# A change to a kernel

A Trainium2 kernel in Tile. Each change is traced through the code before it is run; then its result is given, and at the end why.

## The inputs

From the reference program:

~~~python
D_MODEL = 1024
BATCH = 1
SEQ = 256
DEPTH = 2
CTX_LEN = 256
GRID_W = 64
N_MIXERS = 4
Q_BLOCK = 128
ROPE_THETA = 10000.0
NORM_EPS = 1e-6
N_MOD = 9
D_FF = 2816
NEG_INF = -1e30
DA_QK_DIM = 64
DA_HEADS = D_MODEL // (2 * DA_QK_DIM)
DA_V_DIM = 2 * DA_QK_DIM
DA_QKV = 2 * DA_HEADS * 2 * DA_QK_DIM + DA_HEADS * DA_V_DIM
GA_HEAD_DIM = 128
GA_HEADS = D_MODEL // GA_HEAD_DIM
GA_KV_HEADS = 2
MLA_HEADS = 16
MLA_Q_RANK = 256
MLA_KV_RANK = 128
MLA_NOPE_DIM = 64
MLA_ROPE_DIM = 32
MLA_V_DIM = 64
SWA_HEAD_DIM = 64
SWA_HEADS = D_MODEL // SWA_HEAD_DIM
SWA_KV_HEADS = 2
WINDOW = 128
BAND = Q_BLOCK + 2 * WINDOW
DEPTH_2 = 1
HEAD_DIM = 64
DSA_GROUPS = ((128, 1), (512, 4), (2048, 16))
DSA_HEADS_PER_GROUP = 4
DSA_HEADS = DSA_HEADS_PER_GROUP * len(DSA_GROUPS)
MOBA_HEADS = 8
MOBA_BLOCK = 256
MOBA_TOPK = 3
MOBA_Q_CHUNK = 64
D_FF_2 = ((8 * D_MODEL // 3 + 127) // 128) * 128
DSA_WIDTH = DSA_HEADS * HEAD_DIM
MOBA_WIDTH = MOBA_HEADS * HEAD_DIM
EPS = 1e-6
NEG = -1e30
def setup_inputs(seed=0):
    out = dict(first_inputs(seed))
    for name, value in second_inputs(seed + 1).items():
        if name != "x":
            out[name + "_2"] = value
    return out
def setup_inputs(seed=0):
    import zlib
    import numpy as np
    out = dict(_drawn_inputs(seed))
    spreads = {}
    factors = {'da_subln': 4.321,
     'ga_q_norm': 8.0,
     'ga_k_norm': 8.0,
     'norm_ffn1_2': 8.0,
     'norm_mix_2': 8.0,
     'norm_ffn2_2': 23.447,
     'norm_final_2': 8.123}
    for name, (base, spread) in spreads.items():
        noise = np.random.default_rng([zlib.crc32(name.encode()), seed]).standard_normal(out[name].shape)
        drawn = base * np.exp(spread * noise) if base else spread * noise
        out[name] = __import__('jax').numpy.asarray(drawn.astype(out[name].dtype))
    for name, factor in factors.items():
        out[name] = (out[name] * factor).astype(out[name].dtype)
    return out
~~~

## The kernel

This version passes the check below. Parts that the changes do not touch are left out, as marked.

~~~python
from contextlib import ExitStack
import concourse.bass as bass
import concourse.tile as tile
from concourse import mybir
from concourse._compat import with_exitstack
F32 = mybir.dt.float32
F32R = mybir.dt.float32r
AF = mybir.ActivationFunctionType
ALU = mybir.AluOpType
AX = mybir.AxisListType
P = 128
D = 1024
KB = D // P
S = 256
DFF = 2816
NJ = DFF // P
EPS = 1e-6
GA_SCALE = 128.0 ** -0.5
N_RAW = 5
N_WS = 8
N_SCR = 6
N_ARENA = 34
class Split:
    def __init__(self, pool, tag, name, nblk, width):
        self.width = width
        self.kpu = 1024 // width
        n = -(-nblk // self.kpu)
        self.hi = [pool.tile([P, self.kpu, width], F32R, tag=tag, name=f"{name}_h{i}") for i in range(n)]
        self.lo = [pool.tile([P, self.kpu, width], F32R, tag=tag, name=f"{name}_l{i}") for i in range(n)]
    def at(self, which, k, c0=0, c1=None):
        u = (self.hi if which == 0 else self.lo)[k // self.kpu]
        return u[:, k % self.kpu, c0:(self.width if c1 is None else c1)]
# ... lines 33 to 35 left out
    def __init__(self):
        self.todo = []
    def add(self, due, fn):
        self.todo.append((due, len(self.todo), fn))
    def steps(self, due, steps):
        for dt, fn in steps:
            self.add(due + dt, fn)
    def issue(self):
        for _, _, fn in sorted(self.todo, key=lambda x: x[:2]):
            fn()
class Kern:
    def __init__(self, ctx, tc, a):
# ... lines 48 to 50 left out
        ep = lambda **kw: ctx.enter_context(tc.tile_pool(**kw))
# ... lines 52 to 57 left out
        self.psp = ep(name="psp", bufs=8, space=bass.MemoryType.PSUM)
        self.dp = ep(name="dp", bufs=1, space=bass.MemoryType.DRAM)
        self.n = 0
    def nm(self, s):
        self.n += 1
        return f"{s}{self.n}"
    def ps(self):
        return self.psp.tile([P, 512], F32, tag="ps", name=self.nm("ps"))
    def unit(self, shape, dt=F32):
        return self.ar.tile(shape, dt, tag="u", name=self.nm("u"))
    def scr(self, shape):
        return self.scrp.tile(shape, F32, tag="scr", name=self.nm("scr"))
    def small(self, n):
        return self.sm.tile([P, n], F32, tag=f"sm{n}", name=self.nm("sm"))
    def asplit(self, nblk, width):
        return Split(self.ar, "u", self.nm("s"), nblk, width)
    def split(self, hi, lo, src):
        self.nc.scalar.activation(hi, src, AF.Copy)
        self.nc.vector.tensor_tensor(lo, src, hi.bitcast(F32), ALU.subtract)
    def split_scaled(self, hi, lo, src, scale):
        self.nc.scalar.activation(hi, src, AF.Copy, scale=scale)
        self.nc.vector.scalar_tensor_tensor(lo, src, scale, hi.bitcast(F32), ALU.mult, ALU.subtract)
    def mm3(self, out, lhi, llo, rhi, rlo, start, stop):
        mm = self.nc.tensor.matmul
        mm(out, lhi, rhi, start=start, stop=False)
        mm(out, lhi, rlo, start=False, stop=False)
        mm(out, llo, rhi, start=False, stop=stop)
    def wdma(self, src, shape):
        raw = self.rawp.tile(shape, F32, tag="raw", name=self.nm("raw"))
        self.nc.sync.dma_start(raw, src)
        return raw
    def wsplit(self, raw, arena=False):
        shape = raw.shape
        if arena:
            hi, lo = self.unit(shape, F32R), self.unit(shape, F32R)
        else:
            hi = self.wsp.tile(shape, F32R, tag="ws", name=self.nm("wh"))
            lo = self.wsp.tile(shape, F32R, tag="ws", name=self.nm("wl"))
        self.split(hi, lo, raw)
        return hi, lo
    def wload(self, src, shape, arena=False):
        return self.wsplit(self.wdma(src, shape), arena)
    def wdma256(self, w, c0):
        return [
            self.wdma(w[512 * x:512 * x + 512, c0:c0 + 256].rearrange("(k p) c -> p k c", p=P), [P, 4, 256])
            for x in range(2)
        ]
    def wcols(self, w, c0, nk=KB):
        return self.wload(w[:, c0:c0 + P].rearrange("(k p) c -> p k c", p=P), [P, nk, P])
    def wrows(self, w, k, arena=False):
        return self.wload(w[k * P:(k + 1) * P, :], [P, D], arena)
    def wpair(self, w, kp, c0, n=512):
        return self.wload(
            w[kp * 256:(kp + 1) * 256, c0:c0 + n].rearrange("(k p) c -> p k c", p=P), [P, 2, n]
        )
    def setup(self):
        nc, a, cp = self.nc, self.a, self.cp
        self.ident = cp.tile([P, P], F32, name="ident")
        nc.sync.dma_start(self.ident, a["k_ident"])
        self.junk = cp.tile([P, 512], mybir.dt.bfloat16, name="junk")
        self.mhalf = cp.tile([P, 1], F32, name="mhalf")
        nc.vector.memset(self.mhalf, -0.5)
        cc = cp.tile([16, P], F32, name="cc")
        nc.sync.dma_start(cc[0:8, :], a["c"].rearrange("b (k p) -> (b k) p", p=P))
        nc.sync.dma_start(cc[8:16, :], a["c_ctx"].rearrange("(k p) -> k p", p=P))
        pt = self.ps()
        nc.tensor.transpose(pt[:, 0:16], cc, self.ident[0:16, 0:16])
        self.sc = cp.tile([P, KB, 32], F32, name="sc")
        nc.vector.memset(self.sc, 0.0)
        nc.scalar.activation(
            self.sc[:, :, 0:2], pt[:, 0:16].rearrange("p (s k) -> p k s", s=2), AF.Silu
        )
        self.adab = [self.cols(a["ada_b"][0].rearrange("(k p) -> k p", p=P), 72, "adab0")]
        self.ng = self.cols(a["norm_g"].rearrange("l n (k p) -> (l n k) p", p=P), 96, "ng")
        self.mods = [cp.tile([P, 72, 2], F32, name=f"mods{i}") for i in range(2)]
        self.amod = [cp.tile([P, 3, 2, KB], F32, name=f"amod{i}") for i in range(2)]
        self.gmod = [cp.tile([P, 3, 2, KB], F32, name=f"gmod{i}") for i in range(2)]
        self.sel = cp.tile([P, 2, 2], F32, name="sel")
        iv = self.ident.rearrange("p (h q r) -> p h q r", h=2, q=2)
        nc.vector.tensor_tensor(self.sel, iv[:, 0, :, 0:2], iv[:, 1, :, 0:2], ALU.add)
    def setup_late(self):
        nc, a, cp = self.nc, self.a, self.cp
        self.adab.append(self.cols(a["ada_b"][1].rearrange("(k p) -> k p", p=P), 72, "adab1"))
        n2 = cp.tile([24, P], F32, name="n2")
        for i, nme in enumerate(("norm_ffn1_2", "norm_mix_2", "norm_ffn2_2")):
            nc.scalar.dma_start(n2[8 * i:8 * i + 8, :], a[nme].rearrange("b (k p) -> (b k) p", p=P))
        self.n2 = self.cols(None, 24, "n2c", rows=n2)
    def cols(self, src, n, name, rows=None):
        nc = self.nc
        if rows is None:
            rows = self.scr([n, P])
            nc.scalar.dma_start(rows, src)
        pt = self.ps()
        nc.tensor.transpose(pt[:, 0:n], rows, self.ident[0:n, 0:n])
        t = self.cp.tile([P, n], F32, name=name)
        nc.vector.tensor_copy(t, pt[:, 0:n])
        return t
    def ada_group(self, i, gi):
        nc = self.nc
        w = self.a["ada_w"][i]
        ng = 4 if gi < 4 else 2
        pm = self.ps()
        for k in range(KB):
            for h in range(ng // 2):
                raw = self.rawp.tile([P, D], F32, tag="raw", name=self.nm("ada"))
                c0 = gi * 2048 + h * 1024
                nc.sync.dma_start(raw, w[k * P:(k + 1) * P, c0:c0 + 1024])
                for q in range(2):
                    g = 2 * h + q
                    nc.tensor.matmul(
                        pm[32 * g:32 * g + 32, :], self.sc[:, k, :], raw[:, q * 512:(q + 1) * 512],
                        start=k == 0, stop=k == KB - 1,
                    )
            yield
        np_ = 32 * ng
        ms = self.scr([P, 512])
        nc.scalar.activation(ms[0:np_, :], pm[0:np_, :], AF.Copy)
        yield
        pt = self.ps().rearrange("p (b c) -> p b c", c=P)
        for b in range(4):
            nc.tensor.transpose(pt[:, b, 0:np_], ms[0:np_, b * P:(b + 1) * P], self.ident[0:np_, 0:np_])
        c0 = 16 * gi
        n = 4 * ng
        for s in range(2):
            nc.vector.tensor_tensor(
                self.mods[i][:, c0:c0 + n, s].rearrange("p (g b) -> p g b", b=4),
                pt[:, :, 0:np_].rearrange("p b (g s) -> p g b s", s=32)[:, :, :, s],
                self.adab[i][:, c0:c0 + n].rearrange("p (g b) -> p g b", b=4),
                ALU.add,
            )
        for j in range(3):
            if 3 * j + 1 in (2 * gi, 2 * gi + 1):
                self.mod_a(i, j)
            if 3 * j + 2 in (2 * gi, 2 * gi + 1):
                self.mod_g(i, j)
    def fill(self, n=1):
        while n and self.pending:
            if next(self.pending[0], self) is self:
                self.pending.pop(0)
            else:
                n -= 1
    def mod_a(self, i, j):
        for s in range(2):
            m = 3 * j + 1
            self.nc.vector.scalar_tensor_tensor(
                self.amod[i][:, j, s, :], self.mods[i][:, m * 8:m * 8 + 8, s], 1.0,
                self.ng[:, (6 * i + 2 * j) * 8:(6 * i + 2 * j) * 8 + 8], ALU.add, ALU.mult,
            )
    def mod_g(self, i, j):
        for s in range(2):
            m = 3 * j + 2
            self.nc.vector.scalar_tensor_tensor(
                self.gmod[i][:, j, s, :], self.mods[i][:, m * 8:m * 8 + 8, s],
                1.0 if j == 1 else 0.5,
                self.ng[:, (6 * i + 2 * j + 1) * 8:(6 * i + 2 * j + 1) * 8 + 8], ALU.mult, ALU.mult,
            )
    def bcast_rows(self, col):
        nc = self.nc
        g = self.unit([P, D])
        for h in range(2):
            pt = self.ps()
            for b in range(4):
                k = 4 * h + b
                nc.tensor.transpose(
                    pt[:, b * P:(b + 1) * P], col[:, k:k + 1].to_broadcast([P, P]), self.ident
                )
            nc.scalar.activation(g[:, h * 512:(h + 1) * 512], pt, AF.Copy)
        return g
    def half_squares(self, src, ss):
        self.nc.scalar.activation(self.junk, src, AF.Square, scale=1.0 / 32, accum_out=ss)
    def rstd(self, ss):
        nc = self.nc
        v, r = self.small(1), self.small(1)
        nc.vector.scalar_tensor_tensor(v, ss[:, 0:1], EPS, ss[:, 1:2], ALU.add, ALU.add)
        nc.gpsimd.tensor_tensor(r, v, self.mhalf, ALU.pow)
        return r
    def rstd_of(self, ss, n, width):
        nc = self.nc
        v = self.small(width)
        nc.vector.tensor_scalar(v, ss, 1.0 / n, EPS, ALU.mult, ALU.add)
        r = self.small(width)
        nc.gpsimd.tensor_tensor(r, v, self.mhalf[:, 0:1].to_broadcast([P, width]), ALU.pow)
        return r
    def gated(self, h, y, g, half):
        nc = self.nc
        st = Rec()
        st.yg = []
        def products(k):
            if k == 0:
                st.ss = self.small(2)
            t = self.scr([P, 512])
            nc.vector.tensor_tensor(t, y[k], g[:, k * 512:(k + 1) * 512], ALU.mult)
            self.half_squares(y[k], st.ss[:, k:k + 1])
            st.yg.append(t)
        def stat():
            st.r = self.rstd(st.ss)
        def add():
            for k in range(2):
                sl = slice(k * 512, (k + 1) * 512)
                nc.vector.scalar_tensor_tensor(h[:, sl], st.yg[k], st.r, h[:, sl], ALU.mult, ALU.add)
        return [(-half, lambda: products(0)), (0.0, lambda: products(1)), (0.8, stat), (1.6, add)], 2.4, 0.6
    def plain(self, h, y, half, w=0.5):
        def add(k):
            sl = slice(k * 512, (k + 1) * 512)
            self.nc.vector.scalar_tensor_tensor(h[:, sl], y[k], w, h[:, sl], ALU.mult, ALU.add)
        return [(-half, lambda: add(0)), (0.0, lambda: add(1))], 0.2, half
    def begin(self, lT, nk, nt, w, tail):
        c = Rec()
        c.lT, c.nk, c.nt, c.w, c.tail = lT, nk, nt, w, tail
        c.y = [None] * nt
        c.ws = {}
        c.done = set()
        return c
    def load_rows(self, c, ks, arena=False):
        for kk in ks:
            c.ws[kk] = self.wrows(c.w, kk, arena)
    def piece(self, c, t, ks, halves=(0, 1)):
        if c.y[t] is None:
            c.y[t] = [self.ps(), self.ps()]
        for hf in halves:
            sl = slice(hf * 512, (hf + 1) * 512)
            for k in ks:
                hi, lo = c.ws[k]
                self.mm3(c.y[t][hf], c.lT.at(0, k, t * P, (t + 1) * P), c.lT.at(1, k, t * P, (t + 1) * P),
                         hi[:, sl], lo[:, sl], k == 0, k == c.nk - 1)
                c.done.add((t, k))
    def contract(self, c, residual, nxt):
        nk, nt, tail = c.nk, c.nt, c.tail
        for k0 in range(0, nk - tail, 2):
            if k0 not in c.ws:
                self.load_rows(c, (k0, k0 + 1))
            for t in range(nt):
                if (t, k0) not in c.done:
                    self.piece(c, t, (k0, k0 + 1))
        ks = range(nk - tail, nk)
        self.load_rows(c, ks, arena=True)
        o = Order()
        step = 0.216 * 6 * tail
        for t in range(nt):
            for hf in range(2):
                o.add(step * (t + hf / 2), lambda t=t, hf=hf: self.piece(c, t, ks, (hf,)))
        done = []
        for t in range(nt):
            steps, took, half = residual(t, c.y[t], step / 2)
            o.steps(step * (t + 1) + 0.2, steps)
            done.append((step * (t + 1) + 0.2 + took, half))
        nxt.enter(o, done, step * nt)
        o.issue()
    def to_features(self, out_hi, out_lo, src, nb, scale=1.0):
        pt = self.ps().rearrange("p (b t) -> p b t", t=P)
        for b in range(nb):
            self.nc.tensor.transpose(pt[:, b, :], src[:, b * P:(b + 1) * P], self.ident)
        self.split_scaled(out_hi, out_lo, pt[:, 0:nb, :], scale)
    def transposed_probs(self, pT, p, t, nk):
        pt = self.ps().rearrange("p (b t) -> p b t", t=P)
        for b in range(nk):
            self.nc.tensor.transpose(pt[:, b, :], p[:, b * P:(b + 1) * P], self.ident)
        sl = slice(t * P, (t + 1) * P)
        self.split(pT[0][:, 0:nk, sl], pT[1][:, 0:nk, sl], pt[:, 0:nk, :])
    def pipeline(self, items, stages, lags):
        for step in range(len(items) + max(x for x in lags if x is not None)):
            for fn, lag in zip(stages, lags):
                if lag is None:
                    fn(step)
                elif 0 <= step - lag < len(items):
                    fn(items[step - lag])
class Phase:
    T = S
    def __init__(self, k):
        self.k = k
        self.nc = k.nc
        self.a = k.a
        self.nt = self.T // P
    def scale(self, s):
        raise NotImplementedError
    def bias(self, s):
        return None
    def stats(self, t, half=0.0):
        k, h = self.k, self.h[t]
        st = Rec()
        def squares(hf):
            if hf == 0:
                st.ss = k.small(2)
            k.half_squares(h[:, hf * 512:(hf + 1) * 512], st.ss[:, hf:hf + 1])
        def rstd():
            st.r = k.rstd(st.ss)
        def rows():
            self.xn[t] = k.unit([P, D])
            for hf in range(2):
                sl = slice(hf * 512, (hf + 1) * 512)
                self.nc.vector.tensor_scalar(self.xn[t][:, sl], h[:, sl], st.r, None, ALU.mult)
        return [(-half, lambda: squares(0)), (0.0, lambda: squares(1)), (0.8, rstd), (1.5, rows)], 2.2
    def turn(self, tiles, blocks):
        nc, k = self.nc, self.k
        w = P * len(tiles)
        s = tiles[0] // 2
        pt = k.ps()[:, 0:len(blocks) * w].rearrange("p (b t) -> p b t", t=w)
        for q, b in enumerate(blocks):
            for x, t in enumerate(tiles):
                nc.tensor.transpose(pt[:, q, x * P:(x + 1) * P], self.xn[t][:, b * P:(b + 1) * P], k.ident)
        A, B = self.scale(s), self.bias(s)
        c0 = tiles[0] * P
        for q, b in enumerate(blocks):
            hi, lo = self.xT.at(0, b, c0, c0 + w), self.xT.at(1, b, c0, c0 + w)
            if B is None:
                k.split_scaled(hi, lo, pt[:, q, :], A[:, b:b + 1])
            else:
                f = k.scr([P, w])
                nc.scalar.activation(f, pt[:, q, :], AF.Identity, scale=A[:, b:b + 1], bias=B[:, b:b + 1])
                nc.vector.tensor_copy(hi, f)
                nc.vector.tensor_tensor(lo, f, hi.bitcast(F32), ALU.subtract)
    def enter(self, o, done, t_end):
        self.xT = self.k.asplit(KB, self.T)
        self.xn = [None] * self.nt
        ready = []
        for t in range(self.nt):
            steps, took = self.stats(t, done[t][1])
            o.steps(done[t][0], steps)
            ready.append(done[t][0] + took)
        self.ready = ready
        if self.T == 512:
            for s in range(2):
                for kk in range(4):
                    o.add(ready[2 * s + 1] + 0.9 * kk,
                          lambda s=s, kk=kk: self.turn((2 * s, 2 * s + 1), (2 * kk, 2 * kk + 1)))
        else:
            for t in range(2):
                for kk in range(2):
                    o.add(ready[t] + 0.9 * kk, lambda t=t, kk=kk: self.turn((t,), range(4 * kk, 4 * kk + 4)))
        self.lead(o, t_end)
    def lead(self, o, t_end):
        pass
    def columns(self, p, w, t0, t1):
        hi, lo = w
        for b in range(KB):
            self.k.mm3(p[:, t0:t1], hi[:, b, :], lo[:, b, :],
                       self.xT.at(0, b, t0, t1), self.xT.at(1, b, t0, t1), b == 0, b == KB - 1)
    def tokens(self, pp, w, kp, tiles, n=512):
        hi, lo = w
        for t in tiles:
            for q in range(2):
                b = 2 * kp + q
                self.k.mm3(pp[t][:, 0:n], self.xT.at(0, b, t * P, (t + 1) * P), self.xT.at(1, b, t * P, (t + 1) * P),
                           hi[:, q, :], lo[:, q, :], b == 0, b == KB - 1)
class Modulated(Phase):
    def __init__(self, k, i, j):
        self.i, self.j = i, j
        super().__init__(k)
    def scale(self, s):
        return self.k.amod[self.i][:, self.j, s, :]
    def bias(self, s):
        m = 3 * self.j
        return self.k.mods[self.i][:, m * 8:m * 8 + 8, s]
    def gates(self):
        self.g = [self.k.bcast_rows(self.k.gmod[self.i][:, self.j, s, :]) for s in range(self.nout // 2)]
    def residual(self, t, y, half):
        return self.k.gated(self.h[t], y, self.g[t // 2], half)
class Ffn:
    def next_pair(self, q, jp):
        k = self.k
        w, c0 = (self.wg, self.wu)[q]
        self.w[q] = [k.wsplit(x) for x in k.wdma256(w, c0 + jp * 256)]
        self.p[q] = [k.ps(), k.ps()]
    def lead(self, o, t_end):
        if self.T == S:
            return self.lead_tokens(o, t_end)
        k = self.k
        self.begun = S
        self.w = [None, None]
        self.p = [[None, None] for _ in range(2)]
        def dma(q):
            if q == 0:
                self.raw = [None, None]
            w, c0 = (self.wg, self.wu)[q]
            self.raw[q] = k.wdma256(w, c0)
        def split(q):
            self.w[q] = [k.wsplit(x) for x in self.raw[q]]
            self.p[q] = [k.ps(), k.ps()]
        for q in range(2):
            o.add(t_end - 10 + q, lambda q=q: dma(q))
            o.add(t_end - 5 + 4 * q, lambda q=q: split(q))
            for c in range(2):
                o.add(t_end + 5.2 * q + 2.6 * c, lambda q=q, c=c: self.half(q, c, 0, S))
    def lead_tokens(self, o, t_end):
        k = self.k
        self.w, self.p = [None, None], [[None, None] for _ in range(2)]
        self.tw, raw, self.tok = {}, {}, {}
        parts = [(0, 0), (0, 1), (1, 0)]
        def dma(jp, q):
            w, c0 = (self.wg, self.wu)[q]
            raw[jp, q] = k.wdma256(w, c0 + jp * 256)
        def split(jp, q):
            self.tw[jp, q] = [k.wsplit(x, arena=jp > 0) for x in raw[jp, q]]
        for n, (jp, q) in enumerate(parts):
            o.add(t_end - 15 + 2.6 * n, lambda jp=jp, q=q: dma(jp, q))
            o.add(t_end - 14 + 2.6 * n, lambda jp=jp, q=q: split(jp, q))
            for t in range(2):
                at = (t_end, self.ready[1] + 1.9)[t]
                o.add(at + 2.6 * n, lambda jp=jp, q=q, t=t: self.token_half(jp, q, t))
    def token_half(self, jp, q, t):
        if q == 0:
            self.tok[jp, t] = self.k.ps()
        p = self.tok[jp, t][:, 256 * q:256 * q + 256]
        for b in range(KB):
            hi, lo = self.tw[jp, q][b // 4]
            self.k.mm3(p, self.xT.at(0, b, t * P, (t + 1) * P), self.xT.at(1, b, t * P, (t + 1) * P),
                       hi[:, b % 4, :], lo[:, b % 4, :], b == 0, b == KB - 1)
    def token_post(self, jp, t):
        k, nc = self.k, self.nc
        p = self.tok[jp, t]
        sg, hf = k.scr([P, 256]), k.scr([P, 256])
        nc.scalar.activation(sg, p[:, 0:256], AF.Silu)
        nc.vector.tensor_tensor(hf, sg, p[:, 256:512], ALU.mult)
        def turn():
            u, b0, sl = 2 * jp // 4, 2 * jp % 4, slice(t * P, (t + 1) * P)
            k.to_features(self.hT.hi[u][:, b0:b0 + 2, sl], self.hT.lo[u][:, b0:b0 + 2, sl], hf, 2)
        return turn
    def half(self, q, c, t0, t1):
        p = self.p[q][c]
        for b in range(KB):
            hi, lo = self.w[q][b // 4]
            cc = slice(c * P, (c + 1) * P)
            self.k.mm3(p[:, t0:t1], hi[:, b % 4, cc], lo[:, b % 4, cc],
                       self.xT.at(0, b, t0, t1), self.xT.at(1, b, t0, t1), b == 0, b == KB - 1)
    def post(self, j, pg, pu):
        k, T = self.k, self.T
        sg = k.scr([P, T])
        self.nc.scalar.activation(sg, pg[:, 0:T], AF.Silu)
        hf = k.scr([P, T])
        self.nc.vector.tensor_tensor(hf, sg, pu[:, 0:T], ALU.mult)
        k.split(self.hT.at(0, j), self.hT.at(1, j), hf)
    def body(self, nxt):
        k, T = self.k, self.T
        self.hT = k.asplit(NJ, T)
        first = 0
        late = []
        if T == S:
            first = 2
            self.begun = 0
            (w, c0) = self.wu
            self.tw[1, 1] = [k.wsplit(x) for x in k.wdma256(w, c0 + 256)]
            self.next_pair(0, first)
            for t in range(2):
                late.append(self.token_post(0, t))
            self.token_half(1, 1, 0)
            late.pop(0)()
            self.token_half(1, 1, 1)
            late.pop(0)()
            self.next_pair(1, first)
            for t in range(2):
                late.append(self.token_post(1, t))
        for jp in range(first, NJ // 2):
            t0 = self.begun if jp == 0 else 0
            for q in range(2):
                p = self.p[q]
                for c in range(2):
                    if t0 < T:
                        self.half(q, c, t0, T)
                    if jp:
                        k.fill(self.fills)
                    if late:
                        late.pop(0)()
                    if q:
                        self.post(2 * jp + c, pg[c], p[c])
                pg = p
                if jp + 1 < NJ // 2:
                    self.next_pair(q, jp + 1)
        nxt.h = self.h
        if self.gates:
            self.gates()
        k.contract(k.begin(self.hT, NJ, self.nt, self.wd, 4 if self.nt == 4 else 6), self.residual, nxt)
class ModFfn(Ffn, Modulated):
    fills = 0
    def __init__(self, k, i, j, T):
        self.T = T
        super().__init__(k, i, j)
        self.nout = self.nt
        w = self.a["ffn_w_in"][i, j // 2]
        self.wg, self.wu, self.wd = (w, 0), (w, DFF), self.a["ffn_w_out"][i, j // 2]
class FirstFfn(ModFfn):
    fills = 1
    def start(self):
        nc, k, a = self.nc, self.k, self.a
        self.begun = self.T
        self.xT = k.asplit(KB, self.T)
        self.xn = [None] * 4
        self.p = [[k.ps() for _ in range(2)] for _ in range(2)]
        self.w = [[None, None], [None, None]]
        self.h = [k.unit([P, D]) for _ in range(4)]
        for t in range(4):
            nc.sync.dma_start(self.h[t], (a["x"] if t < 2 else a["ctx"])[0, (t % 2) * P:(t % 2 + 1) * P, :])
        mod = []
        w = [None, None]
        def dma_mod(b):
            mod.append([
                k.wdma(a["ada_w"][0, :, q * D + b * P:q * D + (b + 1) * P].rearrange("(k p) c -> p k c", p=P),
                       [P, KB, P]) for q in range(2)])
        def dma_w(x):
            w[x] = [k.wdma(src[512 * x:512 * x + 512, c0:c0 + 256].rearrange("(k p) c -> p k c", p=P), [P, 4, 256])
                    for src, c0 in (self.wg, self.wu)]
        def split_w(x):
            for q in range(2):
                self.w[q][x] = k.wsplit(w[x][q])
        def mod_products(b):
            pm = k.ps()
            for kk in range(KB):
                for q in range(2):
                    g = 32 * (2 * (kk % 2) + q)
                    nc.tensor.matmul(pm[g:g + 32, 0:P], k.sc[:, kk, :], mod[b][q][:, kk, :],
                                     start=kk < 2, stop=kk >= KB - 2)
            ms = k.scr([P, P])
            nc.scalar.activation(ms, pm[:, 0:P], AF.Copy)
            return pm, ms
        def mod_columns(b, pm, ms):
            pc = pm[:, 256:260].rearrange("p (q s) -> p q s", q=2)
            nc.tensor.matmul(pc, ms, k.sel, start=True, stop=True)
            mv = k.mods[0].rearrange("p (m k) s -> p m k s", k=KB)[:, 0:2, b, :]
            bv = k.adab[0].rearrange("p (m k) -> p m k", k=KB)[:, 0:2, b:b + 1]
            nc.vector.tensor_tensor(mv, pc, bv.to_broadcast([P, 2, 2]), ALU.add)
            nc.vector.scalar_tensor_tensor(k.amod[0][:, 0, :, b], k.mods[0][:, KB + b, :], 1.0,
                                           k.ng[:, b:b + 1].to_broadcast([P, 2]), ALU.add, ALU.mult)
        def turn_in(b):
            pt = k.ps()
            for t in range(4):
                nc.tensor.transpose(pt[:, t * P:(t + 1) * P], self.xn[t][:, b * P:(b + 1) * P], k.ident)
            return pt
        def modulate(b, pt):
            f = k.scr([P, self.T])
            for s in range(2):
                sl = slice(s * S, (s + 1) * S)
                nc.scalar.activation(f[:, sl], pt[:, sl], AF.Identity,
                                     scale=self.scale(s)[:, b:b + 1], bias=self.bias(s)[:, b:b + 1])
            hi, lo = self.xT.at(0, b), self.xT.at(1, b)
            nc.vector.tensor_copy(hi, f)
            nc.vector.tensor_tensor(lo, f, hi.bitcast(F32), ALU.subtract)
        def products(b, q):
            for c in range(2):
                hi, lo = self.w[q][b // 4]
                cc = slice(c * P, (c + 1) * P)
                k.mm3(self.p[q][c], hi[:, b % 4, cc], lo[:, b % 4, cc], self.xT.at(0, b), self.xT.at(1, b),
                      b == 0, b == KB - 1)
        dma_mod(0)
        dma_w(0)
        for b in range(1, 4):
            dma_mod(b)
        o = Order()
        for t in range(4):
            steps, took = self.stats(t)
            o.steps(1.46 * t, steps)
        o.issue()
        pt = None
        for b in range(KB + 1):
            if b < KB:
                pm, ms = mod_products(b)
                nt = turn_in(b)
            if b == 0:
                split_w(0)
            if b:
                products(b - 1, 0)
            if b < KB:
                mod_columns(b, pm, ms)
                modulate(b, nt)
            if b == 2:
                dma_w(1)
            if b == 4:
                split_w(1)
            if 2 <= b < 6:
                dma_mod(b + 2)
            if b:
                products(b - 1, 1)
class PlainFfn(Ffn, Phase):
    fills = 0
    def __init__(self, k, n, wg, wu, wd):
        super().__init__(k)
        self.n = n
        self.wg, self.wu, self.wd = (wg, 0), (wu, 0), wd
    def scale(self, s):
        return self.k.n2[:, 8 * self.n:8 * self.n + 8]
    gates = None
    def residual(self, t, y, half):
        return self.k.plain(self.h[t], y, half)
class DiffAttention(Modulated):
    T = 512
    nout = 4
    def block(self, part, h, r):
        r.part, r.h = part, h
        r.w = self.k.wcols(self.w, part * 1024 + h * P)
        r.p = self.k.ps()
    def lead(self, o, t_end):
        self.w = self.a["da_w_in"][0]
        self.setup(o, t_end)
        self.started = []
        for n, (h, part) in enumerate(((0, 0), (0, 1), (1, 0), (1, 1))):
            r = Rec()
            self.started.append(r)
            o.add(t_end - 8 + 2.6 * n, lambda r=r, h=h, part=part: self.block(part, h, r))
            o.add(t_end + 2.6 * n, lambda r=r: self.columns(r.p, r.w, 0, S))
    def setup(self, o, t_end):
        nc, k, a = self.nc, self.k, self.a
        def consts():
# ... lines 658 to 665 left out
            self.nlam = k.cp.tile([P, 1], F32, name="nlam")
# ... lines 667 to 669 left out
            self.sub = k.cp.tile([P, 1], F32, name="subln")
            nc.sync.dma_start(self.sub, a["da_subln"].rearrange("b d -> d b"))
            nc.vector.tensor_scalar(self.sub, self.sub, 1.0 - lam_init, None, ALU.mult)
            self.onesc = k.cp.tile([P, 1], F32, name="onesc")
# ... lines 674 to 677 left out
    def rope_in(self, r):
        nc, k = self.nc, self.k
        r.dst = k.unit([P, 2, 512], F32R)
        r.x = k.scr([P, S])
        nc.scalar.activation(r.x, r.p[:, 0:S], AF.Copy)
        sc = 0.125 if r.part == 0 else 1.0
        k.split_scaled(r.dst[:, 0, S:512], r.dst[:, 1, S:512], r.p[:, S:512], sc)
    def rope_out(self, r):
        nc, k = self.nc, self.k
        nc.tensor.matmul(r.p[:, 0:S], self.rt[:, 2, 0:P], r.x, start=True, stop=True)
        f = k.scr([P, S])
        nc.vector.tensor_tensor(f, r.p[:, 0:S], self.rt[:, 1, :], ALU.mult)
        nc.vector.tensor_tensor(r.x, r.x, self.rt[:, 0, :], ALU.mult)
        nc.vector.tensor_tensor(f, f, r.x, ALU.add)
        sc = 0.125 if r.part == 0 else 1.0
        k.split_scaled(r.dst[:, 0, 0:S], r.dst[:, 1, 0:S], f, sc)
    def body(self, nxt):
        nc, k, a = self.nc, self.k, self.a
        h = self.h
        hd = k.dp.tile([4, P, D], F32, name="h_spill")
# ... lines 698 to 705 left out
        v = [[k.unit([P, 2, 512], F32R) for _ in range(4)] for _ in range(2)]
        for half in range(2):
            pp = [k.ps() for _ in range(4)]
            for kp in range(4):
                self.tokens(pp, k.wpair(self.w, kp, 2048 + half * 512), kp, range(4))
                if half == 0:
                    self.rope_out(self.started[kp])
            for t in range(4):
                k.split(v[0][2 * half + t // 2][:, t % 2, :], v[1][2 * half + t // 2][:, t % 2, :], pp[t])
        self.oT = k.asplit(8, 512)
        todo = []
# ... lines 717 to 721 left out
                def first(r=r, hh=hh, part=part):
                    self.block(part, hh, r)
                    self.columns(r.p, r.w, 0, S)
                def second(r=r):
                    self.columns(r.p, r.w, S, 512)
                    self.rope_in(r)
                    late.append(lambda: self.rope_out(r))
# ... lines 729 to 739 left out
        def scores(it):
# ... lines 741 to 748 left out
            for sb in range(2):
# ... lines 750 to 752 left out
                k.mm3(sc[:, 0:w], q[pr, 0, tq], q[pr, 1, tq], kk[pr, 0, tk], kk[pr, 1, tk], True, True)
                nc.vector.tensor_reduce(nm[:, sb:sb + 1], sc[:, 0:w], AX.X, ALU.max, negate=True)
                nc.scalar.activation(e[:, sb, 0:w], sc[:, 0:w], AF.Exp,
                                     bias=nm[:, sb:sb + 1], accum_out=den[:, sb:sb + 1])
# ... lines 757 to 762 left out
        def turn(it):
            g = it.g
            if it.tt == 0:
                g.pT = [k.unit([P, 4, S], F32R) for _ in range(2)]
            k.transposed_probs(g.pT, it.pm, it.tt, g.nk)
        def values(it):
            g = it.g
            if it.tt == 0:
                return
            g.po = k.ps()
            c = (g.h % 4) * P
            for b in range(g.nk):
                kb = g.k0 + b
                vh, vl = [x[2 * (g.h // 4) + kb // 2][:, kb % 2, c:c + P] for x in v]
                k.mm3(g.po[:, 0:S], vh, vl, g.pT[0][:, b, :], g.pT[1][:, b, :], b == 0, b == g.nk - 1)
            g.sq = k.scr([P, S])
            nc.scalar.activation(g.sq, g.po[:, 0:S], AF.Square)
# ... lines 780 to 792 left out
        def outs(it):
            g = it.g
            if it.tt == 0:
                return
            of = k.scr([P, S])
            nc.scalar.activation(of, g.po[:, 0:S], AF.Copy, scale=self.sub)
            for tt in range(2):
                nc.tensor.transpose(g.po[:, S + tt * P:S + (tt + 1) * P],
                                    g.rs[:, tt:tt + 1].to_broadcast([P, P]), k.ident)
            nc.vector.tensor_tensor(of, of, g.po[:, S:2 * S], ALU.mult)
            c = slice(g.s * S, (g.s + 1) * S)
            k.split(self.oT.at(0, g.h)[:, c], self.oT.at(1, g.h)[:, c], of)
        def between(step):
            if late:
                late.pop(0)()
            if todo:
                todo.pop(0)()
            k.fill(1 if step % 8 else 2)
            for fn in ahead.get(step, ()):
                fn()
# ... lines 813 to 830 left out
class GroupedAttention(Modulated):
    T = 512
    nout = 2
    def lead(self, o, t_end):
        k = self.k
        self.w = self.a["ga_w_in"][0]
        self.pq = [[None] * 2 for _ in range(2)]
        self.rope_tables(o, t_end)
        def piece(kp):
            if kp == 0:
                self.pq[0] = [k.ps() for _ in range(2)]
            self.tokens(self.pq[0], self.wq[kp], kp, range(2))
        self.wq = [None] * 4
        for kp in range(4):
            def load(kp=kp):
                self.wq[kp] = k.wpair(self.w, kp, 0)
            o.add(t_end - 8 + 2.6 * kp, load)
            o.add(t_end + 2.6 * kp, lambda kp=kp: piece(kp))
    def rope_tables(self, o, t_end):
        nc, k, a = self.nc, self.k, self.a
        def load():
            self.rt = k.unit([P, 2, 2, P])
            nc.sync.dma_start(self.rt, a["k_rope128"])
            self.gn = k.unit([P, 2, P])
            nc.sync.dma_start(self.gn[:, 0, :], a["ga_q_norm"].to_broadcast([P, P]))
            nc.sync.dma_start(self.gn[:, 1, :], a["ga_k_norm"].to_broadcast([P, P]))
        def fold():
            rt, gn = self.rt, self.gn
            self.tabs = tabs = k.unit([P, 2, 2, 2, P])
            sw = lambda x: x.rearrange("p (e two) -> p e two", two=2)
            for qk in range(2):
                for t in range(2):
                    nc.vector.tensor_tensor(tabs[:, qk, t, 0, :], rt[:, t, 0, :], gn[:, qk, :], ALU.mult)
                    for par in range(2):
                        nc.vector.tensor_tensor(
                            sw(tabs[:, qk, t, 1, :])[:, :, par], sw(rt[:, t, 1, :])[:, :, par],
                            sw(gn[:, qk, :])[:, :, 1 - par], ALU.mult)
        self.fold = fold
        o.add(t_end - 8, load)
    def rope(self, dst, src, tabs, nh):
        nc, k = self.nc, self.k
# ... lines 872 to 899 left out
    def body(self, nxt):
# ... lines 901 to 904 left out
        def q_heads(c, t):
            tok = self.heads(self.pq[c][t], t, 0, 4)
            sl = slice(t * P, (t + 1) * P)
            return lambda: k.to_features(qT.hi[c][:, :, sl], qT.lo[c][:, :, sl], tok, 4, GA_SCALE)
        def k_heads(pp, t):
            tok = self.heads(pp[t], t, 1, 2)
            sl = slice(t * P, (t + 1) * P)
            return lambda: k.to_features(kT.hi[0][:, :, sl], kT.lo[0][:, :, sl], tok, 2)
# ... lines 913 to 940 left out
        def scores(it):
            g, t = it.g, it.t
            sc = k.ps()
            k.mm3(sc, qT.at(0, g.x, t * P, (t + 1) * P), qT.at(1, g.x, t * P, (t + 1) * P),
                  kT.at(0, g.kv), kT.at(1, g.kv), True, True)
            nm, den, r = k.small(1), k.small(1), k.small(1)
            nc.vector.tensor_reduce(nm, sc, AX.X, ALU.max, negate=True)
            it.e = k.unit([P, 512])
            nc.scalar.activation(it.e, sc, AF.Exp, bias=nm, accum_out=den)
# ... lines 950 to 954 left out
        def between(step):
            if more and step >= 1:
                more.pop(0)()
        def turn(it):
            g = it.g
            if it.t == 0:
                g.pT = [k.unit([P, 4, S], F32R) for _ in range(2)]
            k.transposed_probs(g.pT, it.e, it.t, 4)
        def values(it):
            g = it.g
            if it.t == 0:
                return
            po = k.ps()
            for b in range(4):
                k.mm3(po[:, 0:S], v[0][:, b, g.kv * P:(g.kv + 1) * P], v[1][:, b, g.kv * P:(g.kv + 1) * P],
                      g.pT[0][:, b, :], g.pT[1][:, b, :], b == 0, b == 3)
            k.split(oT.at(0, g.x), oT.at(1, g.x), po[:, 0:S])
        k.pipeline(items, (scores, between, turn, values), (0, None, 2, 4))
        self.h = nxt.h = self.h[0:2]
        self.gates()
        k.contract(k.begin(oT, 8, 2, a["ga_w_out"][0], 6), self.residual, nxt)
class HybridMixer(Phase):
    def scale(self, s):
        return self.k.n2[:, 8:16]
    def residual(self, t, y, half):
        return self.k.plain(self.h[t], y, half, 0.5)
    def project(self, c0):
        p = self.k.ps()
        self.columns(p, self.k.wcols(self.w, c0), 0, S)
        return p[:, 0:S]
    def lead(self, o, t_end):
        self.w = self.a["w_in_2"][0]
        self.first = []
        def load():
            self.pats = [self.k.unit([P, 2, 2, S]) for _ in range(2)]
            for x in range(2):
                self.nc.sync.dma_start(self.pats[x], self.a["k_pats"][:, 2 * x:2 * x + 2])
            self.first.append(self.k.wcols(self.w, 2304))
        o.add(t_end - 6, load)
    def attend(self, jobs, every):
        nc, k = self.nc, self.k
        items = []
        for oT, ob, heads in jobs:
            j = Rec()
            j.dst = (oT.at(0, ob), oT.at(1, ob))
            for hi, grp in enumerate(heads):
                hd = Rec()
# ... lines 1002 to 1006 left out
        def scores(it):
# ... lines 1008 to 1010 left out
            for g, (qT, kT, pb, base, pat, slope, v) in enumerate(grp):
                pr = slice(base, base + 64)
                sc = k.ps()
                k.mm3(sc[:, 0:wd], qT.at(0, pb, t * P, (t + 1) * P)[pr, :], qT.at(1, pb, t * P, (t + 1) * P)[pr, :],
                      kT.at(0, pb, 0, wd)[pr, :], kT.at(1, pb, 0, wd)[pr, :], True, True)
                nc.vector.scalar_tensor_tensor(e[:, g, 0:wd], self.pats[pat // 2][:, pat % 2, t, 0:wd], slope,
                                               sc[:, 0:wd], ALU.mult, ALU.add)
            nm, den, r = k.small(1), k.small(1), k.small(1)
            ev = e[:, :, 0:wd]
            nc.vector.tensor_reduce(nm, ev, AX.XY, ALU.max, negate=True)
            nc.scalar.activation(ev, ev, AF.Exp, bias=nm, accum_out=den)
            nc.vector.reciprocal(r, den)
            nc.vector.tensor_scalar(ev, ev, r, None, ALU.mult)
        def turn(it):
            hd, t = it.hd, it.t
            nk = t + 1
            if t == 0:
                hd.pT = [k.unit([P, 2, 2, S], F32R) for _ in hd.grp]
            for g in range(len(hd.grp)):
                pt = k.ps().rearrange("p (b t) -> p b t", t=P)
                for b in range(nk):
                    nc.tensor.transpose(pt[:, b, :], it.e[:, g, b * P:(b + 1) * P], k.ident)
                sl = slice(t * P, (t + 1) * P)
                k.split(hd.pT[g][:, 0, 0:nk, sl], hd.pT[g][:, 1, 0:nk, sl], pt[:, 0:nk, :])
# ... lines 1035 to 1050 left out
    def body(self, nxt):
        nc, k, a, h = self.nc, self.k, self.a, self.h
        w = self.w
        hd = k.dp.tile([2, P, D], F32, name="h_spill2")
# ... lines 1055 to 1075 left out
        def vt(dst, n):
            return [[z[n // 4][:, (n % 4) * 2 + b, :] for b in range(2)] for z in dst]
        def qk(dst, x, c0, scale, w0=None):
            if w0:
                p = k.ps()
                self.columns(p, w0, 0, S)
                p = p[:, 0:S]
            else:
                p = self.project(c0 + x * P)
            k.split_scaled(dst.at(0, x), dst.at(1, x), p, scale)
        for x in range(4):
            qk(qb, x, 2304, 0.125, self.first[0] if x == 0 else None)
# ... lines 1088 to 1090 left out
        def every(n=1):
            for _ in range(n):
                if todo:
                    todo.pop(0)()
# ... lines 1095 to 1106 left out
        def up(wsrc, nk, y, x):
            hi, lo = k.wcols(wsrc, x * P, nk)
            p = k.ps()
            for b in range(nk):
                k.mm3(p[:, 0:S], hi[:, b, :], lo[:, b, :], y.at(0, b), y.at(1, b), b == 0, b == nk - 1)
            return p[:, 0:S]
        def gate(c0, x, dst):
            nc.scalar.activation(dst, self.project(c0 + x * P), AF.Tanh, scale=0.5)
        def gated_b(x):
            th = k.scr([P, S])
            gate(4864, x, th)
            nc.vector.scalar_tensor_tensor(fb[x // 4][:, x % 4, :], th, 1.0, up(a["w_up_b_2"][0], 4, yb, x),
                                           ALU.add, ALU.mult)
# ... lines 1120 to 1137 left out
        for x in range(8):
# ... lines 1139 to 1141 left out
            nc.vector.tensor_tensor(f, f, fb[x // 4][:, x % 4, :], ALU.add)
            k.split(mT.at(0, x), mT.at(1, x), f)
        for t in range(2):
            h[t] = k.unit([P, D])
# ... lines 1146 to 1148 left out
class Final(Phase):
    def enter(self, o, done, t_end):
        nc, k, a = self.nc, self.k, self.a
        def load():
            self.g = k.unit([P, D])
            nc.sync.dma_start(self.g, a["norm_final_2"].rearrange("(b d) -> b d", b=1).to_broadcast([P, D]))
        o.add(t_end - 8, load)
        for t in range(2):
            st = Rec()
            def squares(hf, t=t, st=st):
                if hf == 0:
                    st.ss = k.small(2)
                k.half_squares(self.h[t][:, hf * 512:(hf + 1) * 512], st.ss[:, hf:hf + 1])
            def store(t=t, st=st):
                r = k.rstd(st.ss)
                x = k.unit([P, D])
                for hf in range(2):
                    sl = slice(hf * 512, (hf + 1) * 512)
                    nc.vector.scalar_tensor_tensor(x[:, sl], self.h[t][:, sl], r, self.g[:, sl], ALU.mult, ALU.mult)
                    nc.sync.dma_start(a["out"][0, t * P:(t + 1) * P, sl], x[:, sl])
            end, half = done[t]
            o.steps(end, [(-half, lambda sq=squares: sq(0)), (0.0, lambda sq=squares: sq(1)), (0.8, store)])
    def body(self, nxt):
        pass
# ... lines 1173 to 1196 left out
def tile_hybrid_stack(ctx: ExitStack, tc: tile.TileContext, a: dict):
    run(Kern(ctx, tc, a))
def constants():
    import numpy as np
    f4 = np.float32
    def rope(rot, by_features=False):
        rows = S // 64
        row = np.repeat(np.arange(rows), 64).astype(f4)
        col = np.tile(np.arange(64), rows).astype(f4)
        n = rot // 4
# ... lines 1207 to 1211 left out
        if by_features:
            swap = np.zeros((P, S), f4)
            swap[np.arange(P), np.arange(P) ^ 1] = 1.0
            return np.ascontiguousarray(
                np.stack([np.tile(cs.T, (2, 1)), np.tile(sn.T, (2, 1)), swap], axis=1))
# ... lines 1217 to 1230 left out
_INS = [
# ... lines 1232 to 1238 left out
def kernel(**inputs):
# ... lines 1240 to 1245 left out
    data = {name: _np.ascontiguousarray(inputs[name]) for name in _INS}
    data.update(constants())
    arrays, aps = {}, {}
    for name, arr in data.items():
        arrays[f"in_{name}_dram"] = arr
        aps[name] = nc.dram_tensor(
            f"in_{name}_dram", arr.shape, _mybir.dt.from_np(arr.dtype), kind="ExternalInput"
        ).ap()
    aps["out"] = nc.dram_tensor("out_0_dram", (1, S, D), _mybir.dt.float32, kind="ExternalOutput").ap()
# ... lines 1255 to 1259 left out
~~~

## The check

Each version is built for the chip and then run in the instruction-level simulator with its race detector on. The run must end, and the outputs must be finite and agree with the reference within bounds. A version can fail by a data race, a semaphore race, a deadlock, NaN or inf, wrong values, a read of memory that it has not written, or a refusal by the build. The simulator fills memory that was never written with NaN and refuses most reads of bytes that still belong to an earlier tile. Tile gives a tile its slot at its first write; tiles of one tag take their slots in the order in which the code first writes them, while other ready work may be reordered; a deadlock over slots is found when the kernel is built. The race detector takes semaphore waits and drains, with what follows from them, as order. Queue order serves between TensorE's matmuls and transposes, except in the row-tile case below; on another engine it does not order a compute instruction's write after an earlier compute instruction's read, whatever the distance. It also counts as data races, when nothing orders them, two engines on one PSUM bank and 32-partition quadrant, reads included; two matmuls from different row tiles of one tiling mode into one bank and quadrant; and two Pool instructions in which different Q7 cores both read or both write the same 16 partitions, the cores being counted from each operand's start partition. A wait on an engine's compute instruction covers its earlier compute instructions. Most reads of SBUF or PSUM bytes last written under another tensor's name are refused, padding included.

## Change 1, to the kernel above

~~~diff
--- before.py
+++ after.py
@@ -255,12 +255,12 @@
             for k in range(2):
                 sl = slice(k * 512, (k + 1) * 512)
                 nc.vector.scalar_tensor_tensor(h[:, sl], st.yg[k], st.r, h[:, sl], ALU.mult, ALU.add)
-        return [(-half, lambda: products(0)), (0.0, lambda: products(1)), (0.8, stat), (1.6, add)], 2.4, 0.6
+        return [(-half, lambda: products(0)), (0.0, lambda: products(1)), (1.6, stat), (2.6, add)], 3.9, 0.6
     def plain(self, h, y, half, w=0.5):
         def add(k):
             sl = slice(k * 512, (k + 1) * 512)
             self.nc.vector.scalar_tensor_tensor(h[:, sl], y[k], w, h[:, sl], ALU.mult, ALU.add)
-        return [(-half, lambda: add(0)), (0.0, lambda: add(1))], 0.2, half
+        return [(-half, lambda: add(0)), (0.0, lambda: add(1))], 0.8, half
     def begin(self, lT, nk, nt, w, tail):
         c = Rec()
         c.lT, c.nk, c.nt, c.w, c.tail = lT, nk, nt, w, tail
@@ -346,7 +346,7 @@
             for hf in range(2):
                 sl = slice(hf * 512, (hf + 1) * 512)
                 self.nc.vector.tensor_scalar(self.xn[t][:, sl], h[:, sl], st.r, None, ALU.mult)
-        return [(-half, lambda: squares(0)), (0.0, lambda: squares(1)), (0.8, rstd), (1.5, rows)], 2.2
+        return [(-half, lambda: squares(0)), (0.0, lambda: squares(1)), (1.0, rstd), (1.8, rows)], 2.8
     def turn(self, tiles, blocks):
         nc, k = self.nc, self.k
         w = P * len(tiles)
@@ -452,7 +452,7 @@
             o.add(t_end - 15 + 2.6 * n, lambda jp=jp, q=q: dma(jp, q))
             o.add(t_end - 14 + 2.6 * n, lambda jp=jp, q=q: split(jp, q))
             for t in range(2):
-                at = (t_end, self.ready[1] + 1.9)[t]
+                at = (max(t_end, self.ready[0] + 1.9), self.ready[1] + 1.9)[t]
                 o.add(at + 2.6 * n, lambda jp=jp, q=q, t=t: self.token_half(jp, q, t))
     def token_half(self, jp, q, t):
         if q == 0:
~~~

### Trace

1. Hunks.
   - `gated`: `stat` due moves 0.8→1.6, `add` 1.6→2.6, took 2.4→3.9. It touches tags `scr`, `sm2`, `sm1` and tile `h`.
   - `plain`: took 0.2→0.8; the steps are unchanged.
   - `stats`: `rstd` 0.8→1.0, `rows` 1.5→1.8, took 2.2→2.8. It touches `sm2`, `sm1` and arena tag `u`.
   - `lead_tokens`: the t=0 start becomes `max(t_end, self.ready[0] + 1.9)`. It touches the `tok` banks and `tw`.
   - No instruction, shape or index changes. Only `Order.issue` sorts differently, by `(due, index)`.

2. `gated` for one tile, with T = step*(t+1). `products(0)` falls at T+0.2-half, `products(1)` at T+0.2, `stat` at T+1.8 and `add` at T+2.8. `done` is T+4.1 with half 0.6, so the next phase's `squares(0)` is at T+3.5. Could it read `h` before `add` rewrites it? No: 2.8 < 3.5, and `squares(1)` is at 4.1.

3. `plain`: `add(0)` is at T+0.2-half and `add(1)` at T+0.2. `squares(0)` is at T+1.0-half and `squares(1)` at T+1.0. Each half of `h` is updated 0.8 before it is squared. `Final.enter` uses the same `done` and stores at +0.8, after both halves.

4. `stats`: `rstd` at done+1.0 creates `st.r`, `rows` at done+1.8 reads it, and the first turn is at done+2.8. `xn[t]` is therefore written before its transpose. In `FirstFfn.start` the spacing is 1.46. `rstd` of t is at 1.46t+1.0, the next squares at 1.46t+1.46, `rows` at 1.46t+1.8 and the next `rstd` at 1.46t+2.46. With the old 0.8 and 1.5 the sequence was identical, so this part emits the same program.

5. Does a lead product read `xT` before its turn, now that turns come later? Take T=512 after a FFN, tail 4: step = 0.216*6*4 = 5.184 and t_end = 20.736. `ready[1]` = 10.368+0.2+3.9+2.8 = 17.268. The s=0 turns are at 17.268, 18.168, 19.068 and 19.968. `columns`, `half(q, c, 0, S)` and GA's `piece` start at 20.736. Columns 0:256 are complete 0.768 earlier. The s=1 turns end at 27.636+2.7 = 30.336; columns 256:512 are read only in `body`, emitted after `o.issue()`.

6. The contract of `DiffAttention` lies in omitted lines, so its tail is unseen. The new requirement is 2*step+9.6 < 4*step, a step above 4.8. The former one was 2*step+7.5, a step above 3.75. The main loop advances by pairs through `k0 + 1`, so an odd tail would accumulate a block twice. Tail 2 (step 2.592) would already have read `xT` early. Tail 4 or more satisfies both.

7. T=256 after GA, tail 6: step 7.776, t_end 15.552. `ready[0]` = 7.776+0.2+6.7 = 14.676, with turns at 14.676 and 15.576. The second turn is now after t_end, so the old `t_end` start would have read blocks 4..7 before they were written. The new start is max(15.552, 16.576) = 16.576, which closes it. For t=1, `ready[1]` = 22.452, turns end at 23.352 and products start at 24.352. The three parts keep spacing 2.6, so q=0 creates `tok[jp, t]` before q=1 uses it, and each start/stop group in the bank ends before the next opens. After a plain residual `ready[0]` is step+3.8, covered by the same max.

8. `scr` has six slots. With nt=4, half=2.592, `yg(t)` lives over T-2.392..T+2.8, while `products(0)` of t+1 is at T+2.792. Three product tiles are live for an instant. Turns between 17.268 and 19.968 add one transient `f`. The peak stays below six.

9. PSUM: `y` fills 8 banks in the nt=4 main loop. Only `products` read `y`, at unchanged dues. At 17.268 `y[2]` is already free except where its last use at 15.752 has passed; correction: it is fully free, leaving `y[3]` and possibly one turn bank. Lead accumulators add four from 20.736, still at most seven. The T=256 case holds at most four `tok` banks plus transients.

10. Arena at the GA contract: oT 4, rows 12, h 2, g 1, xT 4, xn 2, jp=1 weights 4, total 29 of 34. For nt=4: h 4, live hT 4, g 2, rows 8, xT 8, xn up to 2 before the rows end at 18.144, total 28, plus a few lead tables. `sm2` at tail 6 now has two live: stats ss T+3.5..5.1 against the next gated ss from T+4.088. The pool depth is unseen, but at nt=4 the old dues also gave two (2.0..3.4 against 2.792).

11. `ws`: parts (0,0) and (0,1) hold 8 slots until their t=1 products; part (1,0) uses the arena. The next `wsplit` into `ws` is in `body`, after those products, so no slot cycle forms.

12. Weighing: no step reverses a producer and its consumer. The riskiest access is `token_half(0, 0, 0)` reading blocks 4..7 of `xT`, closed by `max(t_end, self.ready[0] + 1.9)`. The T=512 margin of 0.768 is next. The forecast is a pass, with the unseen DA tail and small-pool depth as residual doubt.

Verdict before the run: it passes the check (chance of passing: 93 in 100).

### Result

The version passed the check.

## Why change 1 passed

A near version read memory that it had not written, or went out of bounds:

~~~text
RuntimeError: Attempt to read data for sbuf tensor s2291_h1_12848 (id: 1980) accessed memory that's potentially conflicting with
  - u2243_12665 (line 67, id: 1945)
~~~

From that version to this one:

~~~diff
--- before.py
+++ after.py
@@ -453,5 +453,5 @@
             o.add(t_end - 14 + 2.6 * n, lambda jp=jp, q=q: split(jp, q))
             for t in range(2):
-                at = (t_end, self.ready[1] + 1.9)[t]
+                at = (max(t_end, self.ready[0] + 1.9), self.ready[1] + 1.9)[t]
                 o.add(at + 2.6 * n, lambda jp=jp, q=q, t=t: self.token_half(jp, q, t))
     def token_half(self, jp, q, t):
~~~

The riskiest place is the first `token_half` read in a `T == S` phase entered after a gated, two-tile, tail-6 contract. There `step` is 7.776 and `t_end` is 15.552. The new delays give `ready[0]` = 7.776+0.2+3.9+2.8 = 14.676, so the turns of tile 0 are due at 14.676 and 15.576. The second turn, which writes blocks 4..7, is 0.024 after `t_end`.

`Order.issue` emits strictly by due value. Tile orders a read only after writes that the code has already emitted, so these dues decide correctness, not just timing. That rule follows from the code and the message.

`max(t_end, self.ready[0] + 1.9)` moves the product to 16.576, one unit after the turn.

The near version starts it at `t_end`, the only line that differs. Its refused read names `s2291_h1`. With `kpu` = 4, unit 1 of a `Split` named in that way holds blocks 4..7, and those bytes still belonged to `u2243`. The message does not say which phase it was; the FFN after `GroupedAttention`, or the `PlainFfn` after the last gated FFN, is likely.

For T=512 the tile-0 and tile-1 turns end at 19.968, before 20.736, with tail 4.

On a chip. No chip run of this version is shown, and a pass in the simulator leaves that open.

The trace in hindsight. The forecast was right. Step 7 decided it: it computed turns at 14.676 and 15.576 against `t_end` 15.552 and said the old start would read blocks 4..7 unwritten, which the near version's message bears out. Recounted, steps 2 to 5 and 7 to 11 hold, among them 17.268, 19.968, 16.576, 24.352 and the arena sums 29 and 28. Step 6 rests on the omitted contract of `DiffAttention`; the pass agrees with a tail of at least 4. Step 10 rests on an unseen small-pool depth, and its `oT` count on an allocation not printed; the pass settles that neither blocks the build. Step 7 names only the case after GA; the gated FFN before `PlainFfn` has the same dues.

To carry over. When delays in a schedule that sorts code emission by due value are changed, recompute for each phase shape the due of the last write against the first dependent read, since a read emitted first gets no dependency on that write.
